# A change to a kernel

A Trainium2 kernel in raw Bass. Each change is traced through the code before it is run; then its result is given, and at the end why.

## The inputs

From the reference program:

~~~python
D_MODEL = 1024
BATCH = 1
SEQ = 512
DEPTH = 2
GRID_W = 64
CTX_LEN = 256
EPS = 1e-6
ROPE_THETA = 10000.0
Q_BLOCK = 128
A_HEADS = 8
A_NOPE = 64
A_ROPE = 32
A_V = 64
A_QK = A_NOPE + A_ROPE
KV_LORA = 256
Q_LORA = 768
A_WIDTH = A_HEADS * A_V
B_HEADS = 4
B_DK = 64
B_DV = 128
B_KW = B_HEADS * B_DK
B_WIDTH = B_HEADS * B_DV
GATE_RANK = 16
GATE_TAU = 16.0
CHUNK = 64
C_HEADS = 16
C_HD = 64
C_WIDTH = C_HEADS * C_HD
WIN_ROWS = 8
WIN_COLS = 16
EVEN_SPLITS = (Q_LORA, KV_LORA, A_ROPE, A_WIDTH, B_KW, B_KW, B_WIDTH, 2 * GATE_RANK, B_WIDTH)
EVEN_IN = sum(EVEN_SPLITS)
ODD_IN = 4 * C_WIDTH
N_EVEN = (DEPTH + 1) // 2
N_ODD = DEPTH // 2
HEAD_DIM = 64
N_HEADS_MOBA = 8
N_HEADS_DIL = 8
N_HEADS_EVEN = N_HEADS_MOBA + N_HEADS_DIL
EVEN_WIDTH = N_HEADS_EVEN * HEAD_DIM
MOBA_BLOCK = 256
MOBA_TOPK = 3
MOBA_Q_CHUNK = 32
DIL_PAIRS = ((128, 1), (512, 4), (2048, 16))
N_HEADS_DIFF = 8
DIFF_HEAD_DIM = 64
DIFF_WIDTH = N_HEADS_DIFF * 2 * DIFF_HEAD_DIM
DIFF_Q_BLOCK = 128
def setup_inputs(seed=0):
    out = dict(first_inputs(seed))
    for name, value in second_inputs(seed + 1).items():
        if name != "x":
            out[name + "_2"] = value
    return out
def setup_inputs(seed=0):
    import zlib
    import numpy as np
    out = dict(_drawn_inputs(seed))
    spreads = {}
    factors = {'norm_g': 2.777,
     'ev_q_norm': 8.0,
     'ev_w_uq': 3.455,
     'ev_kv_norm': 8.0,
     'ev_q_gain': 8.0,
     'ev_k_gain': 8.0,
     'ev_gate_b': 6.049,
     'ev_gla_norm': 5.365,
     'od_q_gain': 8.0,
     'od_k_gain': 8.0,
     'od_rpb': 8.0,
     'even_norm_2': 7.739,
     'odd_lambda_q1_2': 7.984,
     'odd_lambda_k1_2': 5.828,
     'odd_lambda_k2_2': 5.196,
     'odd_subln_2': 3.956,
     'ffn_conv_b_2': 8.0,
     'ffn_norm_2': 3.674}
    for name, (base, spread) in spreads.items():
        noise = np.random.default_rng([zlib.crc32(name.encode()), seed]).standard_normal(out[name].shape)
        drawn = base * np.exp(spread * noise) if base else spread * noise
        out[name] = jnp.asarray(drawn.astype(out[name].dtype))
    for name, factor in factors.items():
        out[name] = (out[name] * factor).astype(out[name].dtype)
    return out
~~~

## The kernel

This version passes the check below. Parts that the changes do not touch are left out, as marked.

~~~python
import math
from contextlib import ExitStack
import numpy as np
import concourse.bass as bass
from concourse import mybir
F32 = mybir.dt.float32
F32R = mybir.dt.float32r
ACT = mybir.ActivationFunctionType
ALU = mybir.AluOpType
AX = mybir.AxisListType
D, L, C = 1024, 512, 256
N = L + C
# ... lines 13 to 17 left out
LAMBDA_INIT = 0.8 - 0.6 * math.exp(-0.3)
# ... lines 19 to 52 left out
def program(nc, tokens, cond, weights, vec, con, gate_w, rpb, late, lam_in, out):
    ctx = ExitStack()
    with ctx:
# ... lines 56 to 59 left out
        XT = sbuf("XT", KC * N)
        HT = sbuf("HT", KC * N)
        WT = sbuf("WT", SLOTS * TILE)
        SB = sbuf("SB", 53184 - 2 * KC * N - SLOTS * TILE)
        PS = ctx.enter_context(nc.psum_tensor("PS", [128, 8, 512], F32))
        sems = {}
        def sem(name):
            if name not in sems:
                sems[name] = ctx.enter_context(nc.semaphore(name))
            return sems[name]
# ... lines 70 to 73 left out
        def chunked(t, at, chunks, width, parts=128):
            return t[0:parts, at:at + chunks * width].rearrange("p (c n) -> p c n", c=chunks)
        def view(at, chunks, width, parts=128):
            return chunked(SB, at, chunks, width, parts)
        def hview(at, chunks, width, parts=128):
            return chunked(HT, at, chunks, width, parts)
        X = chunked(XT, 0, KC, N)
# ... lines 81 to 85 left out
        MOD = SB[:, area(96):top[0]].rearrange("p (c s) -> p c s", s=2)
        MG = SB[:, area(32):top[0]].rearrange("p (c s) -> p c s", s=2)
        STAT = SB[:, area(64):top[0]]
# ... lines 89 to 93 left out
        BIG = (top[0] + 7) // 8 * 8
# ... lines 95 to 186 left out
        class Chain:
            def __init__(self, eng, name):
                self.eng, self.sem, self.n = eng, sem(name), 0
            def link(self, ins):
                self.n += 1
                ins.then_inc(self.sem, 1)
                self.eng.wait_ge(self.sem, self.n)
# ... lines 194 to 222 left out
            def pe(self, pe):
                for j in range(4):
                    t = self.t0 + j
                    if self.k < 2:
                        w = RAW[:, 4 * self.k + j, :]
                        pe.wait_ge(sem(f"raw_in{4 * self.k + j}"), 16)
                    else:
                        w = W[:, t % SLOTS, :]
                        pe.wait_ge(sem(f"w_ready{t % SLOTS}"), (t // SLOTS + 1) * 16)
                    for c in (2 * j, 2 * j + 1):
                        at = 32 * (c % 4)
                        last = pe.matmul(PS[at:at + 32, self.bank, :], COND[:, 32 * c:32 * c + 32],
                                         w[:, (c % 2) * 512:(c % 2) * 512 + 512], start=(c < 4), stop=(c >= 4))
                    last.then_inc(sem("raw_used" if self.k < 2 else "tile_used"), 1)
# ... lines 237 to 531 left out
        def residual_one(v, name, ntok, gate):
            g0 = FIRST_TILE[name]
            def add(t):
# ... lines 535 to 558 left out
        def norm_act(act, name, src, sq, chunks, ntok, width, eps, rs, ready):
# ... lines 560 to 567 left out
            act.activation(rs, result(0, ntok), ACT.Ln, bias=EPSV[:, eps:eps + 1], scale=1.0 / width).then_inc(sem("rs_log"), 1)
            act.wait_ge(sem("rs_log"), i + 1)
            act.activation(rs, rs, ACT.Exp, scale=-0.5).then_inc(sem("rs_ready"), 1)
# ... lines 571 to 588 left out
        def normed_at(name):
            late = [n for n, _, _, _ in LATE_NORMS.values()]
# ... lines 591 to 594 left out
        class Projected:
            made = []
            def __init__(self, name, early):
# ... lines 598 to 607 left out
                self.CS = SB[:, BIG + 14336:BIG + 14336 + L]
                self.SN = SB[:, BIG + 14848:BIG + 14848 + L]
# ... lines 610 to 616 stand in the diff
                    if t == 4:
                        late_sum_pe(pe, self.name)
                        for tb in range(4):
                            last = pe.matmul(PS[:, 5, tb:tb + 1], XSUM[:, tb // 2, (tb % 2) * 128:(tb % 2) * 128 + 128], ONES[:, 0:1],
                                             start=True, stop=True)
# ... lines 622 to 627 stand in the diff
                        if t < 6:
                            pe.wait_ge(sem("evac_dve"), self.d0 - 7 + t)
# ... lines 630 to 638 left out
                    else:
                        half, pair = (t - 16) // 4, (t - 16) % 4
                        for c in range(2):
                            for tb in range(4):
                                if pair == 0 and c == 0:
                                    if half == 0:
# ... lines 645 to 649 left out
                                dst = PS[:, self.value_bank(half, tb), :]
# ... lines 651 to 658 left out
                    if 4 <= t < 20:
                        r = t - 4
                        pe.wait_ge(sem("qk_raw"), self.raw0 + r + 1)
                        if r < 2:
                            pe.wait_ge(sem("rs_log"), self.i + 1)
# ... lines 664 to 670 stand in the diff
                    if t == 4:
                        late_squares_act(act, self.name)
# ... lines 673 to 681 left out
                    if t == 5:
# ... lines 683 to 685 left out
                        act.activation(self.RC, self.RC, ACT.Exp, scale=-0.5).then_inc(sem("rc_ready"), 1)
                    if t < 4:
                        continue
                    if t == 22:
                        output.hi(act, 0, 0)
                        output.hi(act, 0, 1)
# ... lines 692 to 696 left out
                    if 0 <= k < 16:
                        act.wait_ge(sem("tile_used"), self.g0 + k + 1)
# ... lines 699 to 704 stand in the diff
                                act.wait_ge(sem("v_ready"), 6 * self.k + 3 * half + tb + 1)
                            else:
                                act.wait_ge(sem("tile_used"), self.g0 + k + 1)
                            act.activation(VTE[:, tb, half * 512:half * 512 + 512], PS[:, self.value_bank(half, tb), :], ACT.Identity,
                                           bias=NIL, scale=self.RC[:, tb:tb + 1]).then_inc(sem("v_out"), 1)
            def low(self, v, t):
                v.wait_ge(sem("w_hi"), self.w0 + t + 1)
                v.tensor_tensor(split_of(self.name, t)[:, 1, :], W[:, (self.g0 + t) % SLOTS, :], split_of(self.name, t)[:, 0, :].bitcast(F32),
                                ALU.subtract)\
                 .then_inc(sem("w_low"), 1)
            def turned(self, v, r):
# ... lines 716 to 719 left out
                v.tensor_tensor(self.T1[:, r % 2, :], x, self.CS, ALU.mult).then_inc(sem("qk_cos"), 1)
                v.wait_ge(sem("qk_turned"), self.turn0 + r + 1)
                v.tensor_tensor(self.T2[:, r % 2, :], PS[:, 6 + r % 2, :], self.SN, ALU.mult).then_inc(sem("qk_sin"), 1)
                v.wait_ge(sem("qk_cos"), self.turn0 + r + 1)
                v.wait_ge(sem("qk_sin"), self.turn0 + r + 1)
                v.tensor_tensor(x, self.T1[:, r % 2, :], self.T2[:, r % 2, :], ALU.add).then_inc(sem("qk_done"), 1)
            def dve(self, v, add=None):
# ... lines 727 to 732 left out
                for t in range(4, 24):
                    self.low(v, t)
                    if t == 5:
                        v.wait_ge(sem("rs_ready"), self.i + 1)
                        v.wait_ge(sem("late_in"), 32)
                        v.tensor_tensor(pieces(self.CS), pieces(std[1]), XRS, ALU.mult).then_inc(sem("tables"), 1)
                        v.tensor_tensor(pieces(self.SN), pieces(std[2]), XRS, ALU.mult).then_inc(sem("tables"), 1)
# ... lines 740 to 742 left out
            def heads(self, eng):
                eng.wait_ge(sem("qk_done"), self.turn0 + 16)
            def first_values(self, eng):
                eng.wait_ge(sem("v_out"), self.value0 + 4)
            def values(self, eng):
                eng.wait_ge(sem("v_out"), self.value0 + 8)
        class Output:
# ... lines 750 to 773 left out
            def pe(self, pe):
                for t in range(8):
                    for c in range(KC):
                        if t or c == KC - 1:
                            self.chunk_pe(pe, t, c)
# ... lines 779 to 786 left out
            def split_hi(self, act, c):
                act.wait_ge(sem("at_out"), self.att.b["out"] + c + 1)
                act.activation(self.O_HI[:, c, :], self.O[:, c, :], ACT.Copy).then_inc(sem("o_hi"), 1)
            def split_lo(self, v, c):
                v.wait_ge(sem("o_hi"), self.hi0 + c + 1)
                v.tensor_tensor(self.O_LO[:, c, :], self.O[:, c, :], self.O_HI[:, c, :].bitcast(F32), ALU.subtract).then_inc(sem("o_lo"), 1)
            def act(self, act):
                self.split_hi(act, KC - 1)
                f0 = FIRST_TILE[self.following]
                for t in range(8):
                    if t < 7:
                        self.hi(act, t + 1, 0)
                        self.hi(act, t + 1, 1)
                    late_hi_one(act, self.following, t)
                    if 1 <= t < 5:
                        k = t - 1
                        act.wait_ge(sem(f"w_ready{(f0 + k) % SLOTS}"), ((f0 + k) // SLOTS + 1) * 16)
                        act.activation(split_of(self.following, k)[:, 0, :], W[:, (f0 + k) % SLOTS, :], ACT.Copy).then_inc(sem("w_hi"), 1)
            def dve(self, v, add):
                self.split_lo(v, KC - 1)
                h0 = split_at[self.following][0]
                for c in range(KC + 1):
                    if c < KC:
                        add(c)
                    if c >= 1:
                        v.wait_ge(sem("h_hi"), h0 + c)
                        v.scalar_tensor_tensor(H_LO[:, c - 1, :], X[:, c - 1, 0:L], gain_late(self.following, c - 1),
                                               H_HI[:, c - 1, :].bitcast(F32), ALU.mult, ALU.subtract).then_inc(sem("h_lo"), 1)
                    if 2 <= c < 6:
                        low_w_dve(v, self.following, c - 2, (FIRST_TILE[self.following] + c - 2) % SLOTS)
            def pool(self, g):
                for t in range(8):
                    for h in range(2):
                        g.wait_ge(sem("half_hi"), 2 * (self.half0 + t) + h + 1)
                        g.tensor_tensor(OUT_HALF[:, h, 1, :], W[:, (self.g0 + t) % SLOTS, h * 512:h * 512 + 512],
                                        OUT_HALF[:, h, 0, :].bitcast(F32), ALU.subtract).then_inc(sem("half_lo"), 1)
        class Latent:
# ... lines 824 to 836 left out
            def wide(self, b, parts):
# ... lines 838 to 918 left out
            def pe(self, pe):
                self.q_tile(pe, 0)
                pe.wait_ge(sem("states"), 24)
                self.sums(pe, 0)
                self.sums(pe, 1)
                self.q_tile(pe, 1)
                self.sums(pe, 2)
                pe.wait_ge(sem("lat_added"), 6)
                for b, lo, hi in halves(N):
                    last = pe.matmul(PS[:, 6 + b, 0:hi - lo], ONES, self.SUMQ[:, lo:hi], start=True, stop=True)
                last.then_inc(sem("lat_summed"), 1)
                self.sums(pe, 3)
                self.q_tile(pe, 2)
                pe.wait_ge(sem("lat_added"), 8)
                pe.wait_ge(sem("lat_eps"), 2)
                for b, lo, hi in halves(N):
                    pe.matmul(PS[:, 6 + b, 0:hi - lo], ONES, self.SUMKV[:, lo:hi], start=True, stop=True)
                for b in range(6):
                    last = pe.matmul(PS[:, 7, 300 + b:301 + b], self.SUMKV[:, b * 128:b * 128 + 128], ONES[:, 0:1],
                                     start=True, stop=True)
                last.then_inc(sem("lat_summed"), 1)
                for h in range(17):
                    if h in (1, 2, 4):
                        self.q_tile(pe, {1: 3, 2: 4, 4: 5}[h])
                    if h in (5, 7, 9, 11):
                        self.k_tile(pe, (h - 5) // 2)
                    if h < 16:
                        self.sums(pe, 4 + h)
                    if h >= 1:
                        self.turned(pe, h - 1)
                    if h >= 14:
                        self.value(pe, 2 * (h - 14))
                        self.value(pe, 2 * (h - 14) + 1)
# ... lines 952 to 1098 left out
        class Window:
# ... lines 1100 to 1264 left out
            def pe(self, pe):
                self.first_pe(pe)
                for u in range(2, 24):
                    self.unit_pe(pe, u)
                    if u < 18:
                        self.sums_pe(pe, u - 2)
                self.values_pe(pe)
# ... lines 1272 to 1323 left out
            def factor(self, act, n):
# ... lines 1325 to 1331 left out
                act.activation(rs, rs, ACT.Exp, scale=-0.5).then_inc(sem("ho_rs"), 1)
# ... lines 1333 to 1335 left out
            def take_value(self, eng, copy, k):
                half, b = divmod(k, 6)
# ... lines 1338 to 1340 left out
            def act(self, act):
                self.take(act, 0)
                for w in range(3, 32):
                    self.unit_hi(act, w, 0)
                    if 4 <= w < 20:
                        self.factor(act, w - 4)
                    self.unit_hi(act, w, 1)
                    if w % 2 and w <= 24:
                        self.take(act, w - 1)
                    if w == 3:
                        self.square(act, 0)
                    if 3 <= w < 18:
                        self.square(act, w - 2)
                    if 24 <= w:
                        j = w - 24
                        self.evacuated(act, 16 + j)
                        last = act.activation(ZO[:, j, :], ZO[:, j, :], ACT.Silu)
                        if j == 7:
                            last.then_inc(sem("z_silu"), 1)
                    if w == 28:
                        for k in range(0, 6, 2):
                            self.take_value(act, lambda o, i: act.activation(o, i, ACT.Copy), k).then_inc(sem("evac_act"), 1)
                for k in range(6, 12, 2):
                    self.take_value(act, lambda o, i: act.activation(o, i, ACT.Copy), k).then_inc(sem("evac_act"), 1)
            def out_dve(self, v):
                self.split_lo(v, 7)
                add = residual_one(v, "ev_out", N, lambda t, b: MOD[:, 16 + t, b:b + 1])
# ... lines 1368 to 1379 left out
                for c in range(KC + 1):
                    if c < KC:
                        v.tensor_tensor(H[:, c, 0:L], H[:, c, 0:L], self.RS[:, 0:L], ALU.mult).then_inc(sem("od_normed"), 1)
                    if c >= 1:
                        v.wait_ge(sem("o_hi"), KC + 2 + c)
                        v.scalar_tensor_tensor(HN_LO[:, c - 1, 0:L], H[:, c - 1, 0:L], MOD[:, 23 + c, 0:1],
                                               HN_HI[:, c - 1, 0:L].bitcast(F32), ALU.add, ALU.subtract).then_inc(sem("o_lo"), 1)
# ... lines 1387 to 1389 left out
                for c in range(KC + 1):
                    if c < KC:
                        v.tensor_tensor(H[:, c, L:N], H[:, c, L:N], self.RS[:, L:N], ALU.mult).then_inc(sem("normed"), 1)
                    if c >= 1:
                        v.wait_ge(sem("h_hi"), KC + c)
                        v.scalar_tensor_tensor(HN_LO[:, c - 1, L:N], H[:, c - 1, L:N], MOD[:, 23 + c, 1:2],
                                               HN_HI[:, c - 1, L:N].bitcast(F32), ALU.add, ALU.subtract).then_inc(sem("h_lo"), 1)
            def added_x(self, v, c):
# ... lines 1398 to 1400 left out
                if c == 1:
                    v.tensor_tensor(self.SUMX, self.SQX[:, 0, :], self.SQX[:, 1, :], ALU.add).then_inc(sem("od_added"), 2)
                else:
                    v.wait_ge(sem("od_added"), c)
                    v.tensor_tensor(self.SUMX, self.SUMX, self.SQX[:, c % 2, :], ALU.add).then_inc(sem("od_added"), 1)
            def dve(self, v):
                for u in range(25):
# ... lines 1408 to 1410 left out
                    if 4 <= u < 20:
                        x, ntok, gain, _, _ = self.head(u - 4)
                        v.wait_ge(sem("ho_rs"), u - 3)
                        v.scalar_tensor_tensor(x, x, gain, self.RH[:, u % 2, 0:ntok], ALU.mult, ALU.mult).then_inc(sem("ho_normed"), 1)
                for k in range(1, 12, 2):
                    self.take_value(v, lambda o, i: v.tensor_copy(o, i), k).then_inc(sem("evac_dve"), 1)
            def pool(self, g):
                for t in range(8):
                    for h in range(2):
                        g.wait_ge(sem("half_hi"), 2 * (self.gate0 + t) + h + 1)
                        g.tensor_tensor(W_HALF[:, h, 1, :], W[:, (self.e0 + t) % SLOTS, h * 512:h * 512 + 512],
                                        W_HALF[:, h, 0, :].bitcast(F32), ALU.subtract).then_inc(sem("half_lo"), 1)
                    if t in (3, 4):
                        g.wait_ge(sem("o_hi"), KC + t - 2)
                        g.tensor_tensor(self.FIRST[:, t - 3, 1, :], self.RAW[:, t - 3, :], self.FIRST[:, t - 3, 0, :].bitcast(F32),
                                        ALU.subtract).then_inc(sem("first_lo"), 2)
                for w in range(2, 32):
                    for h in range(2):
                        g.wait_ge(sem("half_hi"), 2 * (self.w0 + w) - 4 + h + 1)
                        g.tensor_tensor(W_HALF[:, h, 1, :], W[:, (self.g0 + w) % SLOTS, h * 512:h * 512 + 512],
                                        W_HALF[:, h, 0, :].bitcast(F32), ALU.subtract).then_inc(sem("half_lo"), 1)
# ... lines 1432 to 1435 left out
                eng.wait_ge(sem("ho_normed"), 16)
        class Pairs:
# ... lines 1438 to 1445 stand in the diff
                self.steps = [(u, t, lo, hi) for u, (pair, rows) in enumerate(units) for t, lo, hi in rows]
                self.S, self.U = len(self.steps), len(units)
                self.twice = 2 if width <= 512 else 1
                self.ring = lag + 1
                self.first = [min(s for s in range(self.S) if self.steps[s][0] == u) for u in range(self.U)]
                self.final = [max(s for s in range(self.S) if self.steps[s][0] == u) for u in range(self.U)]
                self.groups = []
                a = d = k = 0
                for s in range(self.S):
                    here = []
                    n = each * self.blocks(s)
                    for g in range((n + 3) // 4):
                        dve = g in dve_takes
# ... lines 1459 to 1463 left out
                for name, n in [("scored", 2 * self.S), ("masked", 2 * self.S), ("exped", 2 * self.S), ("turned", k), ("by_act", a),
                                ("by_dve", d), ("valued", self.S), ("inverted", self.U), ("spread", self.U),
                                ("rows", 0 if gate else self.U), ("gated", self.U if gate else 0),
                                ("half", 2 * self.S if mask and width > 512 else 0), ("out", self.U)]:
# ... lines 1468 to 1502 left out
            def scores(self, pe, s):
                u, t, lo, hi = self.steps[s]
                pair, n = self.units[u][0], hi - lo
                parts = [(0, n)] if n <= 512 else [(512, n), (0, 512)]
                for k, (b, e) in enumerate(parts):
                    for a in range(2):
                        if k == 0 and s >= self.twice:
                            if self.mask:
                                pe.wait_ge(sem("at_masked"), self.b["masked"] + 2 * (s - self.twice) + a + 1)
                            else:
                                pe.wait_ge(sem("at_exped"), self.b["exped"] + 2 * (s - self.twice) + a + 1)
                        last = pe.matmul(PS[:, self.bank(s, a) + b // 512, 0:e - b], self.q_of(pair, a)[:, 128 * t:128 * t + 128],
                                         self.k_of(pair, a)[:, lo + b:lo + e], start=True, stop=True)
                        if k == len(parts) - 1:
                            last.then_inc(sem("at_scored"), 1)
# ... lines 1518 to 1528 left out
            def values(self, pe, s):
# ... lines 1530 to 1542 left out
            def spread(self, pe, u):
# ... lines 1544 to 1547 left out
                        last = pe.matmul(PS[64 * a:64 * a + 64, 7, at:at + 128], self.small(32, s, a).broadcast_to([128, 64]),
                                         IDENT, start=True, stop=True)
# ... lines 1550 to 1556 stand in the diff
                    if 0 <= s - self.lag < self.S:
                        self.turns(pe, s - self.lag)
                    if 0 <= s - self.lag - 1 < self.S:
                        self.values(pe, s - self.lag - 1)
                        if s - self.lag - 1 in self.final:
                            self.spread(pe, self.final.index(s - self.lag - 1))
                self.following.ahead_pe(pe)
            def exps(self, act, s):
                u = self.steps[s][0]
                if s >= self.ring:
                    act.wait_ge(sem("at_turned"), self.b["turned"] + self.groups[s - self.ring][-1][4] + 1)
                if s == self.first[u] and u >= 2:
                    act.wait_ge(sem("at_inverted"), self.b["inverted"] + u - 1)
                for a in range(2):
                    act.wait_ge(sem("at_masked"), self.b["masked"] + 2 * s + a + 1)
                    src = self.SM[:, a, 0:128 * self.blocks(s)] if self.mask else self.score_ps(s, a)
                    act.activation(self.p(s, a), src, ACT.Exp, bias=self.least(s, a), scale=-1.0 if self.mask else 1.0,
                                   accum_out=self.small(16, s, a)).then_inc(sem("at_exped"), 1)
# ... lines 1575 to 1581 left out
                           .then_inc(sem("at_by_act"), 1)
            def act(self, act):
# ... lines 1584 to 1590 stand in the diff
                        lo, hi = self.cols(u)
                        act.wait_ge(sem("at_spread"), self.b["spread"] + u + 1)
                        if u >= 1:
                            act.wait_ge(sem("at_out"), self.b["out"] + u)
                        act.activation(self.RT[:, 0:hi - lo], PS[:, 7, 0:hi - lo], ACT.Copy).then_inc(sem("at_rows"), 1)
                    if s - self.lag - 3 in self.final:
                        self.following.split_hi(act, self.final.index(s - self.lag - 3))
            def maxima(self, v, s):
                for a in range(2):
# ... lines 1600 to 1602 left out
                    v.tensor_reduce(self.least(s, a), self.score_ps(s, a), AX.X, ALU.max, negate=True).then_inc(sem("at_masked"), 1)
            def masked(self, v, s):
# ... lines 1605 to 1608 left out
                for a in range(2):
# ... lines 1610 to 1612 left out
                    if n > 512:
                        v.tensor_tensor_reduce(out=self.SM[:, a, 512:n], in0=PS[:, self.bank(s, a) + 1, 0:n - 512],
                                               in1=NIL.broadcast_to([128, n - 512]), scale=-self.scale, scalar=-NEG,
                                               op0=ALU.add, op1=ALU.min, accum_out=ATS[:, 8 + a:9 + a]).then_inc(sem("at_half"), 1)
                for a in range(2):
                    if n > 512:
                        v.wait_ge(sem("at_half"), self.b["half"] + 2 * s + a + 1)
                    w = min(n, 512)
                    v.tensor_tensor_reduce(out=self.SM[:, a, 0:w], in0=PS[:, self.bank(s, a), 0:w], in1=self.mask(u, a, t),
                                           scale=-self.scale, scalar=ATS[:, 8 + a:9 + a] if n > 512 else -NEG,
                                           op0=ALU.add, op1=ALU.min, accum_out=self.least(s, a)).then_inc(sem("at_masked"), 1)
# ... lines 1624 to 1669 left out
        class Differences(Pairs):
# ... lines 1671 to 1673 left out
            def values(self, pe, s):
# ... lines 1675 to 1691 left out
            def sums(self, pe, u):
# ... lines 1693 to 1699 left out
                    last = pe.matmul(PS[:, 5, 128 * t:128 * t + 128], ATS[:, at:at + 1].broadcast_to([128, 128]), IDENT,
                                     start=False, stop=(t == 3))
# ... lines 1702 to 1708 stand in the diff
                    if 0 <= s - self.lag < self.S:
                        self.turns(pe, s - self.lag)
                    if 0 <= s - self.lag - 1 < self.S:
                        self.values(pe, s - self.lag - 1)
                    if s - self.lag - 2 == self.final[-1]:
                        self.following.ahead_pe(pe)
                    if s - self.lag - 2 in self.final:
                        self.sums(pe, self.final.index(s - self.lag - 2))
            def exps(self, act, s):
                u = self.steps[s][0]
                if s == self.first[u] and u >= 2:
                    act.wait_ge(sem("df_levelled"), u - 1)
                if s >= self.ring:
                    act.wait_ge(sem("at_turned"), self.b["turned"] + self.groups[s - self.ring][-1][4] + 1)
                for a in range(2):
                    act.wait_ge(sem("at_masked"), self.b["masked"] + 2 * s + a + 1)
                    act.activation(self.p(s, a), self.SM[:, a, 0:128 * self.blocks(s)], ACT.Exp, bias=self.least(s, a), scale=-1.0,
                                   accum_out=self.small(16, s, a)).then_inc(sem("at_exped"), 1)
# ... lines 1727 to 1732 left out
            def act(self, act):
                for s in range(self.S + self.lag + 4):
                    if s - self.lag - 2 in self.final:
                        u = self.final.index(s - self.lag - 2)
                        act.wait_ge(sem("at_valued"), self.b["valued"] + self.final[u] + 1)
                        if u >= 1:
                            act.wait_ge(sem("df_summed"), u)
                        act.activation(self.SQ, PS[:, 6 + u % 2, :], ACT.Square).then_inc(sem("df_squared"), 1)
                    if s - self.lag - 3 in self.final:
                        u = self.final.index(s - self.lag - 3)
                        act.wait_ge(sem("df_summed"), u + 1)
                        if u >= 1:
                            act.wait_ge(sem("at_out"), self.b["out"] + u)
                        act.activation(self.RT, PS[:, 5, :], ACT.Ln, scale=1.0 / (128 * (1 - LAMBDA_INIT) ** 2)).then_inc(sem("df_log"), 1)
                        act.wait_ge(sem("df_log"), u + 1)
# ... lines 1748 to 1754 stand in the diff
            def blend(self, v, s):
# ... lines 1756 to 1759 left out
                v.scalar_tensor_tensor(r, self.small(16, s, 0), NLAM, self.small(32, s, 1), ALU.mult, ALU.mult).then_inc(sem("df_ratio"), 1)
                v.wait_ge(sem("df_ratio"), s + 1)
                v.scalar_tensor_tensor(self.p(s, 0), self.p(s, 1), r, self.p(s, 0), ALU.mult, ALU.add).then_inc(sem("df_blended"), 1)
            def dve(self, v):
                for s in range(self.S + self.lag + 4):
                    if s < self.S:
                        self.masked(v, s)
                    if 0 <= s - 1 < self.S:
                        self.blend(v, s - 1)
                        if s - 1 in self.final:
# ... lines 1770 to 1773 left out
                            v.scalar_tensor_tensor(ATS[:, 48 + 4 * (u % 2):52 + 4 * (u % 2)], ATS[:, at:at + 4], 128 * DIFF_EPS,
                                                   ATS[:, at:at + 4], ALU.mult, ALU.mult).then_inc(sem("df_levelled"), 1)
                    if s - self.lag - 3 in self.final:
                        u = self.final.index(s - self.lag - 3)
                        v.wait_ge(sem("df_rs"), u + 1)
                        v.scalar_tensor_tensor(self.dest(self.units[u][0]), PS[:, 6 + u % 2, :], vec_("subln"), self.RT,
                                               ALU.mult, ALU.mult).then_inc(sem("at_out"), 1)
# ... lines 1781 to 1786 left out
        att_mla = Pairs(MLA_UNITS, lambda i, a: QH[:, 2 * i + a, :], lambda i, a: KH[:, 2 * i + a, :],
                        lambda i, a, c: V1[:, c, 128 * i + 64 * a:128 * i + 64 * a + 64], 1.0, TMP, 1,
                        lambda i: PROJ[:, ZA + i, :], gate=lambda i: PROJ[:, ZA + i, :], rt_at=TMP + 6144, width=N, wide=1536,
                        dve_takes=(2,))
# ... lines 1791 to 1806 left out
        att_od = Pairs([(i, [(t, 0, N) for t in range(4)]) for i in range(8)], lambda i, a: QO[64 * a:64 * a + 64, i, :],
                       lambda i, a: KO[64 * a:64 * a + 64, i, :],
                       lambda i, a, c: VTO[:, c, 128 * i + 64 * a:128 * i + 64 * a + 64], 1.0, TMO, 1,
                       lambda i: QO[:, i, :], mask=window_bias, bias_in=window_in, gate=lambda i: ZO[:, i, :],
                       sm_at=BIG + 26624, rt_at=BIG + 28160, width=N, wide=1536, dve_takes=(2,))
        assert att_od.end <= BIG + 26624
        QKE, VTE = view(BIG, 16, L), view(BIG + 8192, 4, D)
        PE_AT = BIG + 12288
# ... lines 1815 to 1820 left out
        def causal_mask(kind_of):
            return lambda u, a, t: MASKS[:, kind_of(u), M_AT[t]:M_AT[t] + 128 * t + 128]
        causal_q = lambda i, a: QKE[64 * a:64 * a + 64, i, :]
        causal_k = lambda i, a: QKE[64 * a:64 * a + 64, i + 8, :]
        qkv_e2 = Projected("e2_in", False)
# ... lines 1826 to 1838 stand in the diff
        out_df = Output(2, "df_out", "up1", att_df, 4096)
        G = view(BIG, FC, L)
# ... lines 1841 to 1855 left out
        DECAYS = [STAT[:, 32:56], STAT[:, 0:24]]
# ... lines 1857 to 1860 left out
        def _(sp):
            sp.dma_start(COND, cond).then_inc(sem("cond_in"), 16)
            sp.dma_start(SB[:, vec_at:vec_at + NVEC], vec).then_inc(sem("vec_in"), 16)
            for c in range(0, KC, 2):
                sp.dma_start(X[:, c:c + 2, :], tokens[:, c:c + 2, :]).then_inc(sem(f"x_in{c // 2}"), 16)
# ... lines 1866 to 1907 left out
            sp.dma_start(LAMS, lam_in).then_inc(sem("lam_in"), 16)
# ... lines 1909 to 1940 left out
        def _(pe):
# ... lines 1942 to 2005 left out
            def outputs(m):
# ... lines 2007 to 2011 left out
                for p in range(2):
# ... lines 2013 to 2016 left out
                    for k in range(2):
                        half = k if z == 0 else 1 - k
# ... lines 2019 to 2064 left out
            def ffn_pe(l):
                project_split_pe(pe, f"up{l}")
                d0 = ev_base[f"up{l}"][1]
                def body(q, s, rnd, slot):
# ... lines 2069 to 2075 left out
                    for n in [4, 5, 6, 7, 0, 1, 2, 3] if first else range(8):
# ... lines 2077 to 2083 left out
                            last = pe.matmul(PS[:, n, :], lo, ghi, start=False, stop=(u == FC - 1))
                        if end and n < 7:
# ... lines 2086 to 2100 stand in the diff
            final_sum_pe(pe)
        @block.scalar
        def _(act):
            chain = Chain(act, "act_chain")
# ... lines 2105 to 2108 left out
            for c in range(KC):
                if c % 2 == 0:
                    act.wait_ge(sem(f"x_in{c // 2}"), 16)
                act.activation(H[:, c, :], X[:, c, :], ACT.Square).then_inc(sem("squared"), 1)
# ... lines 2113 to 2116 left out
            act.activation(RS0, RS0, ACT.Exp, scale=-0.5).then_inc(sem("rs_ready"), 1)
# ... lines 2118 to 2155 left out
            for z in range(2):
# ... lines 2157 to 2159 left out
                if z == 0:
                    act.activation(qt, SB_, ACT.Exp)
                    act.activation(kt, SB_, ACT.Exp, scale=-1.0)
                    act.activation(DECAYS[z], SB_[:, at:1536:64], ACT.Exp).then_inc(sem("exp_b"), 1)
                    act.wait_ge(sem("gate_d"), z + 1)
                    act.activation(KDECS[z].rearrange("p b n -> p (b n)"), SD, ACT.Exp).then_inc(sem("exp_d"), 1)
                else:
# ... lines 2167 to 2169 left out
                    act.activation(kt, SB_, ACT.Exp, scale=-1.0).then_inc(sem("exp_b"), 1)
                    act.activation(KD_RAW, SD.rearrange("p (c n) -> p c n", c=4), ACT.Exp).then_inc(sem("exp_d"), 1)
# ... lines 2172 to 2206 left out
            def ffn_act(l):
# ... lines 2208 to 2229 left out
                    act.activation(down_g(l, t)[0], G[:, t, :], ACT.Copy).then_inc(sem("g_hi"), 1)
# ... lines 2231 to 2241 stand in the diff
            act.preload_act_table_set("natural_log_exp_and_others")
            att_df.act(act)
            out_df.act(act)
            ffn_act(1)
# ... lines 2246 to 2249 left out
            act.activation(RS[:, 0:L], RS[:, 0:L], ACT.Exp, scale=-0.5).then_inc(sem("rs_ready"), 1)
        @block.vector
        def _(v):
            chain = Chain(v, "dve_chain")
            v.wait_ge(sem("vec_in"), 16)
            def gain_of(l, lo, n):
                at = vec_at + VEC["norm_g"] + 8 * l + lo
                return v.scalar_tensor_tensor(MG[:, 8 * l + lo:8 * l + lo + n, :], MOD[:, 24 * l + 8 + lo:24 * l + 8 + lo + n, :], 1.0,
                                              SB[:, at:at + n].unsqueeze(2).broadcast_to([128, n, 2]), ALU.add, ALU.mult)
            for n, (a, b) in enumerate([(0, 1), (2, 3), (0, 2), (4, 5), (0, 4), (6, 7), (0, 6)]):
# ... lines 2260 to 2262 left out
                v.tensor_tensor(H[:, a, :], H[:, a, :], H[:, b, :], ALU.add).then_inc(sem("sq_added"), 1)
            v.wait_ge(sem("rs_ready"), 1)
            for part in range(2):
                for c in range(4 * part, 4 * part + 4):
                    v.tensor_tensor(H[:, c, :], X[:, c, :], RS0, ALU.mult).then_inc(sem("normed"), 1)
# ... lines 2268 to 2301 left out
            def scaled_qk(z, lo, hi):
# ... lines 2303 to 2305 left out
                v.tensor_tensor(k, k, PROJ[:, GK:GK + 2, lo:hi], ALU.mult).then_inc(sem("gla_qk"), 1)
                v.wait_ge(sem("exp_d"), z + 1)
                kd, kt = (t.rearrange("p b n -> p (b n)")[:, 2 * lo:2 * hi] for t in (KDECS[z], KTM))
                if z == 0:
                    v.tensor_tensor(kd, kd, kt, ALU.mult).then_inc(sem("gla_kd"), 1)
                else:
                    kd, kt = (t.rearrange("p (c n) -> p c n", c=2) for t in (kd, kt))
                    v.tensor_tensor(kd, KD_RAW[:, lo // 192:hi // 192, :], kt, ALU.mult).then_inc(sem("gla_kd"), 1)
# ... lines 2314 to 2321 left out
            for m, (z, n, b) in enumerate(GLA_ORDER):
# ... lines 2323 to 2336 left out
                for k in range(2):
                    s = 2 * n + k
                    half = k if z == 0 else 1 - k
# ... lines 2340 to 2370 left out
            def ffn_dve(l):
                name = f"up{l}"
                g0, d0, w0 = FIRST_TILE[name], ev_base[name][1], split_at[name][1]
                def conv(q, s):
# ... lines 2375 to 2385 left out
                    if s % 2:
                        v.wait_ge(sem("conved"), q * 8 + (44 * l + s + 1))
                        v.wait_ge(sem("gate_silu"), q * 4 + (FC * l + s // 2 + 1))
                        v.tensor_tensor(G[:, q * 4 + s // 2, :], a, SG[:, (s // 2) % 2, :], ALU.mult).then_inc(sem("acted"), 1)
                def low_g(q, s):
                    v.wait_ge(sem("g_hi"), q * 8 + (FC * l + s + 1))
                    hi, lo = down_g(l, 8 * q + s)
                    v.tensor_tensor(lo, G[:, 8 * q + s, :], hi.bitcast(F32), ALU.subtract).then_inc(sem("g_lo"), 1)
                def scaled(q, s):
# ... lines 2395 to 2397 left out
                    v.tensor_tensor(pieces(UT[:, s % 2, :]), pieces(PS[:, s, :]), XRS, ALU.mult).then_inc(sem("evac_dve"), 1)
# ... lines 2399 to 2426 left out
            def down_one(l):
                def add(n):
                    if n < 7:
                        v.wait_ge(sem("down_done"), 7 * l + n + 1)
                    else:
                        v.wait_ge(sem("tile_used"), FIRST_TILE[f"down{l}"] + FC)
                    v.tensor_tensor(X[:, n, 0:L], PS[:, n, :], X[:, n, 0:L], ALU.add).then_inc(sem("evac_dve"), 1)
                return add
            out_od.dve(v, residual_one(v, "od_out", L, lambda t, b: MOD[:, 40 + t, 0:1]))
            qkv_e2.dve(v)
            qkv_e2.heads(v)
            att_e.dve(v)
            att_e.wait(v)
            out_e2.dve(v, residual_one(v, "e2_out", L, None))
            late_sum_dve(v, "up0")
            ffn_dve(0)
            qkv_df.dve(v, down_one(0))
            v.wait_ge(sem("lam_in"), 16)
            P2 = LAMS.rearrange("p (k d) -> p k d", k=4)
            chain.link(v.tensor_tensor(P2[:, 0:2, :], P2[:, 0:2, :], P2[:, 2:4, :], ALU.mult))
            v.tensor_reduce(STAT[:, 26:28], P2[:, 0:2, :], AX.X, ALU.add).then_inc(sem("lam_dots"), 1)
            v.wait_ge(sem("lam_exp"), 1)
            chain.link(v.tensor_tensor(NLAM, STAT[:, 29:30], STAT[:, 28:29], ALU.subtract))
            chain.link(v.tensor_scalar(NLAM, NLAM, LAMBDA_INIT, None, ALU.subtract))
            qkv_df.heads(v)
            att_df.dve(v)
            att_df.wait(v)
            out_df.dve(v, residual_one(v, "df_out", L, None))
            late_sum_dve(v, "up1")
# ... lines 2456 to 2460 left out
            norm_dve(v, "n_fin", X, H5, KC, L, RS[:, 0:L], gain_vec("final_norm"))
# ... lines 2462 to 2479 left out
        for half in range(2):
# ... lines 2481 to 2611 left out
~~~

## The check

Each version is built for the chip and then run in the instruction-level simulator with its race detector on. The run must end, and the outputs must be finite and agree with the reference within bounds. A version can fail by a data race, a semaphore race, a deadlock, NaN or inf, wrong values, a read of memory that it has not written, or a refusal by the build. The simulator fills memory that was never written with NaN and refuses most reads of bytes that still belong to an earlier tile.

## Change 1, to the kernel above

~~~diff
--- before.py
+++ after.py
@@ -610,7 +610,7 @@
                 self.RC = STAT[:, 56:60]
             def value_bank(self, half, tb):
                 return tb + 4 * half
-            def pe(self, pe):
+            def pe(self, pe, att):
                 pe.wait_ge(sem("evac_act"), after(self.prev)[0])
                 first_two_pe(pe, self.name, self.d0 - 8)
                 for t in range(2, 24):
@@ -622,6 +622,11 @@
                         last.then_inc(sem("col_summed"), 1)
                     if t == 5:
                         pe.wait_ge(sem("rc_log"), self.k + 1)
+                    if t == 23:
+                        self.heads(pe)
+                        self.first_values(pe)
+                        for s in range(att.ahead):
+                            att.scores(pe, s)
                     pe.wait_ge(sem("w_low"), self.low0 + t + 1)
                     hi, lo = (W_SPLIT[:, t % 2, k, :] for k in range(2))
                     if t < 16:
@@ -664,7 +669,7 @@
                         else:
                             pe.wait_ge(sem("qk_sin"), self.turn0 + r - 1)
                         pe.matmul(PS[:, 6 + r % 2, :], std[0], QKE[:, r, :], start=True, stop=True).then_inc(sem("qk_turned"), 1)
-            def act(self, act, output):
+            def act(self, act, output, att):
                 for t in range(0 if self.early else 4, 26):
                     if t == 3:
                         late_hi_act(act, self.name)
@@ -699,6 +704,10 @@
                         act.activation(QKE[:, k, :], PS[:, k % 6, :], ACT.Copy).then_inc(sem("qk_raw"), 1)
                     if k in (19, 23):
                         half = (k - 16) // 4
+                        if half:
+                            self.heads(act)
+                            for s in range(att.ahead):
+                                att.exps(act, s)
                         act.wait_ge(sem("rc_ready"), self.k + 1)
                         for tb in range(4):
                             if tb < 3:
@@ -1438,8 +1447,8 @@
             total = dict.fromkeys(("scored", "masked", "exped", "turned", "by_act", "by_dve", "valued", "inverted", "spread", "rows",
                                    "gated", "half", "out"), 0)
             def __init__(self, units, q_of, k_of, v_of, scale, p_at, lag, dest, mask=None, bias_in=None, gate=None,
-                         sm_at=None, rt_at=None, width=512, wide=1024, dve_takes=(), each=2, values_in=None):
-                self.values_in = values_in
+                         sm_at=None, rt_at=None, width=512, wide=1024, dve_takes=(), each=2, values_in=None, ahead=0):
+                self.values_in, self.ahead = values_in, ahead
                 self.units, self.q_of, self.k_of, self.v_of = units, q_of, k_of, v_of
                 self.scale, self.lag, self.mask, self.bias_in = scale, lag, mask, bias_in
                 self.gate, self.dest, self.each = gate, dest, each
@@ -1550,7 +1559,7 @@
                 last.then_inc(sem("at_spread"), 1)
             def pe(self, pe):
                 for s in range(self.S + self.lag + 1):
-                    if s < self.S:
+                    if self.ahead <= s < self.S:
                         self.scores(pe, s)
                     if s == self.lag and self.values_in:
                         self.values_in(pe)
@@ -1584,7 +1593,7 @@
                 for s in range(self.S + self.lag + 2):
                     if 0 <= s - self.lag < self.S:
                         self.copies_act(act, s - self.lag)
-                    if s < self.S:
+                    if self.ahead <= s < self.S:
                         self.exps(act, s)
                     if self.gate is None and s - self.lag - 1 in self.final:
                         u = self.final.index(s - self.lag - 1)
@@ -1702,7 +1711,7 @@
                 last.then_inc(sem("df_summed"), 1)
             def pe(self, pe):
                 for s in range(self.S + self.lag + 3):
-                    if s < self.S:
+                    if self.ahead <= s < self.S:
                         self.scores(pe, s)
                     if s == self.lag and self.values_in:
                         self.values_in(pe)
@@ -1748,7 +1757,7 @@
                         act.activation(self.RT, self.RT, ACT.Exp, scale=-0.5).then_inc(sem("df_rs"), 1)
                     if 0 <= s - self.lag < self.S:
                         self.copies_act(act, s - self.lag)
-                    if s < self.S:
+                    if self.ahead <= s < self.S:
                         self.exps(act, s)
                     if s - self.lag - 4 in self.final[:-1]:
                         self.following.split_hi(act, self.final.index(s - self.lag - 4))
@@ -1826,13 +1835,13 @@
         qkv_df = Projected("df_in", True)
         att_e = Pairs([(i, CAUSAL) for i in range(8)], causal_q, causal_k,
                       lambda i, a, c: VTE[:, c, 128 * i + 64 * a:128 * i + 64 * a + 64], 0.125, PE_AT, 2, lambda i: OFE[:, i, :],
-                      mask=causal_mask(lambda u: u // 4), values_in=qkv_e2.values, sm_at=PE_AT + 5120, rt_at=PE_AT + 6144, dve_takes=(0,))
+                      mask=causal_mask(lambda u: u // 4), values_in=qkv_e2.values, sm_at=BIG + 27136, rt_at=PE_AT + 6144, dve_takes=(0,), ahead=2)
         assert att_e.end <= PE_AT + 5120
         LAMS = SB[:, BIG + 24064:BIG + 24064 + 256]
         NLAM = STAT[:, 24:25]
         att_df = Differences([(i, CAUSAL) for i in range(8)], causal_q, causal_k,
                              lambda i, a, c: VTE[:, c, 128 * i:128 * i + 128], 0.125, PE_AT, 3, lambda i: OFE[:, i, :],
-                             mask=causal_mask(lambda u: 0), values_in=qkv_df.values, sm_at=PE_AT + 5120, rt_at=PE_AT + 6144, sq_at=PE_AT + 6656, wide=512)
+                             mask=causal_mask(lambda u: 0), values_in=qkv_df.values, sm_at=BIG + 27136, rt_at=PE_AT + 6144, sq_at=PE_AT + 6656, wide=512, ahead=2)
         OUT_HALF = over("OUT_HALF", "HT", KC * L, [128, 2, 2, TILE // 2])
         out_od = Output(0, "od_out", "e2_in", att_od, 8192)
         out_e2 = Output(1, "e2_out", "up0", att_e, 4096)
@@ -2086,15 +2095,11 @@
                             last.then_inc(sem("down_done"), 1)
                     last.then_inc(sem("tile_used"), len(together))
                 tiles(f"down{l}", FC, body)(pe)
-            qkv_e2.pe(pe)
-            qkv_e2.heads(pe)
-            qkv_e2.first_values(pe)
+            qkv_e2.pe(pe, att_e)
             att_e.pe(pe)
             out_e2.pe(pe)
             ffn_pe(0)
-            qkv_df.pe(pe)
-            qkv_df.heads(pe)
-            qkv_df.first_values(pe)
+            qkv_df.pe(pe, att_df)
             att_df.pe(pe)
             out_df.pe(pe)
             ffn_pe(1)
@@ -2231,11 +2236,11 @@
                 if l == 1:
                     act.preload_act_table_set("natural_log_exp_and_others")
                 tiles(f"down{l}", FC, down)(act)
-            qkv_e2.act(act, out_e2)
+            qkv_e2.act(act, out_e2, att_e)
             att_e.act(act)
             out_e2.act(act)
             ffn_act(0)
-            qkv_df.act(act, out_df)
+            qkv_df.act(act, out_df, att_df)
             act.wait_ge(sem("lam_dots"), 1)
             act.activation(STAT[:, 28:30], STAT[:, 26:28], ACT.Exp).then_inc(sem("lam_exp"), 1)
             qkv_df.heads(act)
~~~

### Trace

1. The hunks in order.
 - `Projected.pe` takes `att`.
 - At `t == 23` the PE now runs `self.heads(pe)`, `self.first_values(pe)` and `att.scores(pe, s)` for `s` below `att.ahead`. This touches `qk_done`, `v_out`, `at_scored` and the score banks.
 - `Projected.act` takes `att`.
 - At `k == 23` (`half == 1`) ACT runs `self.heads(act)` and `att.exps(act, s)` before the second value evacuation. This touches `at_masked`, `at_exped`, SM and the P ring.
 - `Pairs.__init__` gains `ahead=0`.
 - `Pairs.pe`, `Pairs.act`, `Differences.pe` and `Differences.act` skip steps below `ahead`.
 - `att_e` and `att_df` move `sm_at` from `PE_AT + 5120` to `BIG + 27136` and set `ahead=2`.
 - The PE block drops its four `heads`/`first_values` calls after the projections and passes `att`.
 - The ACT block passes `att`; the lines around it keep their order.

2. PE at t = 23, and its banks. `value_bank` returns `tb + 4 * half`, so tiles 16 to 19 fill banks 0 to 3 and tiles 20 to 23 fill banks 4 to 7. Could the early scores overwrite unread values? `first_values` waits `v_out >= value0 + 4`, which ACT increments after reading banks 0 to 3. The body of `bank(s, a)` is left out. With `twice = 2`, two steps and two heads need four banks, and only 0 to 3 are free at that point. If `bank` gives those four, as the `first_values` wait suggests, the scores are ordered after the evacuation. The operands QKE are covered by `heads`, which waits `qk_done >= turn0 + 16`. Nothing printed breaks this access; the bank formula itself is unseen.

3. Can the PE block at t = 23? `qk_done` reaches 16 once DVE has added r = 15. The turned matmul for r = 15 stands at `r = t - 4`, that is t = 19. DVE does its `turned` calls inside its own loop to t = 23, and `low(v, 23)` needs only `w_hi` from ACT. The four `v_out` come from ACT at `k == 19`, before `k == 23`, and their waits, `v_ready` and `tile_used` to `g0 + 20`, are met by PE work at t = 19. So the PE passes the new waits and issues scores 0 and 1. For `s < twice` there is no `at_masked` wait in `scores`. `last.then_inc(sem("at_scored"), 1)` then fires four times.

4. Step counts. `CAUSAL` gives several rows per unit, so steps 0 and 1 belong to unit 0 and the `u >= 2` waits in `exps` do not apply. `s >= self.ring` is false with ring 3 (lag 2) or ring 4 (lag 3). Later loops start scores and exps at s = 2, so each step is issued once and the totals behind `self.b[...]` remain correct. The removed PE waits `heads` and `first_values` were moved inside `pe`, so no PE wait is lost. `values_in` still stands at `s == self.lag`.

5. Memory. Each causal step is at most 512 wide, so SM takes 2 * 512 words: `BIG + 27136` to `BIG + 28160`. `att_od` already used `BIG + 26624` to `BIG + 28160` for its own SM and RT from there on, so the range lies inside SB. `LAMS` occupies `BIG + 24064` to `BIG + 24320`, disjoint. The P ring starts at `PE_AT = BIG + 12288`, just where VTE (`BIG + 8192`, 4096 words) ends. CS at `BIG + 14336` is no longer read once `qk_done` is full, and ACT waits for that in `heads`. The places of W_SPLIT and H_LO are left out, so their overlap with the P ring cannot be decided.

6. ACT at k = 23, first network, e2. The quoted wait is `act.wait_ge(sem("at_masked"), self.b["masked"] + 2 * s + a + 1)`. Who increments it? `masked`, called in `att_e.dve(v)`. The DVE order is `qkv_e2.dve(v)`, `qkv_e2.heads(v)`, `att_e.dve(v)`. Does `qkv_e2.dve` need anything that ACT does after the exps? It needs `w_hi` to tile 23, `squared`, `qk_raw` and `rs_ready`, all issued at smaller k. So DVE arrives at `masked(0)`, reads the scores of step 3, and releases ACT. `masked(1)` may wait for `at_exped` of step 0, which ACT gives next. ACT then evacuates half 1 into VTE. The e2 chain advances.

7. ACT at k = 23, second network, df. ACT now runs, inside `qkv_df.act(act, out_df, att_df)`, `att.exps(act, 0)` with the same wait on `at_masked`. DVE's queue at that point reads, in order: `qkv_df.dve(v, down_one(0))`, `v.wait_ge(sem("lam_in"), 16)`, the P2 product, `v.tensor_reduce(STAT[:, 26:28], ...).then_inc(sem("lam_dots"), 1)`, `v.wait_ge(sem("lam_exp"), 1)`, two NLAM operations, `qkv_df.heads(v)`, and only then `att_df.dve(v)`, where `self.masked(v, s)` is called. Does anything set `lam_exp` earlier? The ACT block reads `qkv_df.act(act, out_df, att_df)`, then `act.wait_ge(sem("lam_dots"), 1)`, then `act.activation(STAT[:, 28:30], STAT[:, 26:28], ACT.Exp).then_inc(sem("lam_exp"), 1)`. That increment stands after the whole of `qkv_df.act`.

8. Values by hand. At the stop `at_masked` equals `b["masked"]`, since all earlier attentions have finished. ACT needs `b["masked"] + 1`. `lam_dots` is 1, `lam_exp` is 0, and DVE needs 1. ACT waits for DVE's `masked(0)`; DVE waits for ACT's lambda exponent. Could another increment of `at_masked` serve? The base is cumulative, and the printed increments come from `maxima` and `masked` on the vector queue, which is held. The Trainium skill's overview says each engine has its own instruction stream and synchronizes only through semaphores, and its PSUM page calls the ScalarE and VectorE queues strict FIFO, so neither can pass its wait. The PE finishes t = 23 and then waits in `att_df.pe` as well.

9. Weighing. The df cycle is met on every schedule: ACT in `exps(0)`, DVE at `lam_exp`. The e2 instance has no lambda handshake and goes through. An overlap of the moved SM or the early P writes with hidden buffers in the e2 instance would be seen earlier, but no printed line shows one. The forecast is a run that proceeds through the first causal attention and stops at the differential attention, with ACT and DVE waiting on each other.

Verdict before the run: it deadlocks (chance of passing: 3 in 100).

### Result

The version deadlocked.

~~~text
DeadlockException: Deadlock detected!
simulate(): machine quiescent with 43 timeline(s) still parked — deadlock:
  core 0 I-10756: parked on SemWait { wait: SyncWait { sync_type: semaphore, id: 129, ant_name: Some("at_masked"), wait_mode: sem_ge_imm, wait_value: Some(177), wait_reg: None }, receive_overhead_ns: 29 }
  core 0 I-15301: parked on SemWait { wait: SyncWait { sync_type: semaphore, id: 129, ant_name: Some("at_masked"), wait_mode: sem_ge_imm, wait_value: Some(177), wait_reg: None }, receive_overhead_ns: 8 }
[cut]
~~~

## Trying a fix

Steps 7 and 8 found this. Earlier bases total 176, likely 48 + 64 + 64, so 177 fits ACT's `exps(0)`, head 0, and the PE's `scores(2)`, head 0; the DVE line is cut. `lam_exp` must precede `exps(0)`; placing it there spares e2, which lacks this handshake.

~~~diff
--- before.py
+++ after.py
@@ -1728,4 +1728,7 @@
                 if s == self.first[u] and u >= 2:
                     act.wait_ge(sem("df_levelled"), u - 1)
+                if s == 0:
+                    act.wait_ge(sem("lam_dots"), 1)
+                    act.activation(STAT[:, 28:30], STAT[:, 26:28], ACT.Exp).then_inc(sem("lam_exp"), 1)
                 if s >= self.ring:
                     act.wait_ge(sem("at_turned"), self.b["turned"] + self.groups[s - self.ring][-1][4] + 1)
@@ -2242,6 +2245,4 @@
             ffn_act(0)
             qkv_df.act(act, out_df, att_df)
-            act.wait_ge(sem("lam_dots"), 1)
-            act.activation(STAT[:, 28:30], STAT[:, 26:28], ACT.Exp).then_inc(sem("lam_exp"), 1)
             qkv_df.heads(act)
             act.preload_act_table_set("natural_log_exp_and_others")
~~~

DVE reaches `lam_dots` from work that ACT issued before `k == 23`, ACT answers with `lam_exp`, and `masked(0)` then raises `at_masked` to 177 for ACT and the PE. The exponential still runs once, on the same STAT columns. The remaining risks are a left-out wait in front of the LAMS load that needs later ACT work, and an overlap of the moved SM or the early P writes that the stop hid. Both seem less likely than a pass. Chance of passing: 80 in 100.

The patched version passed the check.

The pass confirms that the early `lam_exp` breaks the cycle and that the feared LAMS wait and overlaps do not fail in the simulator; the patched version was not run on a chip. It cures the fault and gives up no part of the change. "`lam_exp` must precede `exps(0)`" is too strong: the vector queue's `lam_exp` wait and NLAM operations could instead move behind `masked(1)`, before `blend(0)`. The 48, the 64 of `att_e` (the rows of `CAUSAL`) and "before `k == 23`" rested on left-out lines.

## Why change 1 failed

A wait placed earlier in one engine's queue must not depend on a signal that another engine gives only after an instruction still behind that wait. The rule is from the code plus the Trainium skill: engines run their own streams and meet only at semaphores, with ACT and DVE queues strict FIFO. Before change 1, ACT gave the lambda exponential ahead of `att_df.act`, where its first `exps` then stood. A chip would hang too (not run).

The trace in hindsight. The forecast was right. Step 7 decided it, and step 8 followed the values and rightly left the PE waiting in `att_df.pe`.

Step 6 is false in "reads the scores of step 3": `masked(0)` reads those of step 0, the first it is called with. Its outcome for the e2 network stands, since the run reached the differential attention.

Steps 2, 3, 5 and 6 leaned on left-out lines: the `bank` formula, DVE's `turned` calls, the place of W_SPLIT and H_LO, and the waits opening `masked`. The patched version passed in the simulator with the same early scores and `sm_at`, which settles those doubts there.

To carry over. When a step that waits on another engine is moved earlier in a queue, list everything the other engine must pass before it signals, and check that none of it is issued later in the moved step's own queue. Do this for each instance, as here only the second network had the lambda handshake.
